# A change to a kernel

A Trainium2 kernel in raw Bass. Each change is traced through the code before it is run; then its result is given, and at the end why.

## The inputs

From the reference program:

~~~python
D_MODEL = 1024
BATCH = 1
SEQ = 256
DEPTH = 2
DEC_BATCH = 8
DEC_SEQ = 1
PAST_LEN = 1024
PAGE_SIZE = 128
HEAD_DIM = 64
DSWA_GROUPS = ((128, 1), (512, 4), (2048, 16))
HEADS_PER_GROUP = 2
A_HEADS = HEADS_PER_GROUP * len(DSWA_GROUPS)
A_WIDTH = A_HEADS * HEAD_DIM
A_OUT = HEADS_PER_GROUP * HEAD_DIM
CONV_WIDTH = 384
CONV_K = 3
C_HEADS = 4
C_DK = 64
C_DV = 64
C_WIDTH = C_HEADS * C_DK
CHUNK = 64
N_BRANCH = 3
D_FF = 4 * D_MODEL
ROPE_THETA = 10000.0
EPS = 1e-6
NEG_BIG = -1e30
LB_FLOOR = 1e-30
IN_COLS = 3 * A_WIDTH + 3 * CONV_WIDTH + 4 * C_WIDTH + N_BRANCH * D_MODEL
kernel_name = 'hybrid_dilated_conv_hgrn2_step'
_drawn_inputs = setup_inputs
def setup_inputs(seed: int = 0) -> dict:
    key = jax.random.key(seed)
    ks = jax.random.split(key, 24)
    d = D_MODEL
    def nrm(k, shape, scale=1.0):
        return jax.random.normal(k, shape, jnp.float32) * scale
    def kv_shape(win):
        return (DEPTH, DEC_BATCH, win, 2, HEADS_PER_GROUP, HEAD_DIM)
    return {
        'x_prompt': nrm(ks[0], (BATCH, SEQ, d)),
        'x_sample': nrm(ks[1], (DEC_BATCH, DEC_SEQ, d)),
        'cache_kv_w128': nrm(ks[2], kv_shape(DSWA_GROUPS[0][0])),
        'cache_kv_w512': nrm(ks[3], kv_shape(DSWA_GROUPS[1][0])),
        'cache_kv_w2048': nrm(ks[4], kv_shape(DSWA_GROUPS[2][0])),
        'state_conv': nrm(ks[5], (DEPTH, DEC_BATCH, CONV_K - 1, CONV_WIDTH)),
        'state_hgrn': nrm(ks[6], (DEPTH, DEC_BATCH, C_HEADS, C_DK, C_DV), 0.3),
        'w_in': nrm(ks[7], (DEPTH, d, IN_COLS), d ** -0.5),
        'b_gate': nrm(ks[8], (DEPTH, N_BRANCH * d), 0.1),
        'norm1': 1.0 + nrm(ks[9], (DEPTH, d), 0.05),
        'conv_w': nrm(ks[10], (DEPTH, CONV_K, CONV_WIDTH), CONV_K ** -0.5),
        'hgrn_lb': nrm(ks[11], (DEPTH, C_WIDTH), 0.5),
        'hgrn_norm': 1.0 + nrm(ks[12], (DEPTH, C_WIDTH), 0.05),
        'w_pa': nrm(ks[13], (DEPTH, A_OUT, d), A_OUT ** -0.5),
        'w_pb': nrm(ks[14], (DEPTH, CONV_WIDTH, d), CONV_WIDTH ** -0.5),
        'w_pc': nrm(ks[15], (DEPTH, C_WIDTH, d), C_WIDTH ** -0.5),
        'w_o': nrm(ks[16], (DEPTH, d, d), d ** -0.5),
        'norm2': 1.0 + nrm(ks[17], (DEPTH, d), 0.05),
        'w_up': nrm(ks[18], (DEPTH, d, D_FF), d ** -0.5),
        'w_down': nrm(ks[19], (DEPTH, D_FF, d), D_FF ** -0.5),
        'norm_f': 1.0 + nrm(ks[20], (d,), 0.05),
    }
def setup_inputs(seed=0):
    import zlib
    import numpy as np
    out = dict(_drawn_inputs(seed))
    spreads = {}
    factors = {'hgrn_norm': 2.861}
    for name, (base, spread) in spreads.items():
        noise = np.random.default_rng([zlib.crc32(name.encode()), seed]).standard_normal(out[name].shape)
        drawn = base * np.exp(spread * noise) if base else spread * noise
        out[name] = __import__('jax').numpy.asarray(drawn.astype(out[name].dtype))
    for name, factor in factors.items():
        out[name] = (out[name] * factor).astype(out[name].dtype)
    return out
~~~

## The kernel

This version passes the check below. Parts that the changes do not touch are left out, as marked.

~~~python
from contextlib import ExitStack
import numpy as np
import concourse.bass as bass
from concourse import mybir
F32 = mybir.dt.float32
F32R = mybir.dt.float32r
U32 = mybir.dt.uint32
ALU = mybir.AluOpType
ACT = mybir.ActivationFunctionType
AX_X = mybir.AxisListType.X
P = 128
D_MODEL, DEPTH, PROMPT, SAMPLES, PAST = 1024, 2, 256, 8, 1024
TOK = PROMPT + SAMPLES
KT = D_MODEL // P
HD = 64
HALF = P // 2
GROUPS = ((128, 1), (512, 4), (2048, 16))
NG = len(GROUPS)
# ... lines 19 to 26 left out
CT_Q, CT_K, CT_V, CT_HB, CT_GB, CT_GC, CT_CQ, CT_CF, CT_CI, CT_CO, CT_GATE = 0, 3, 6, 9, 12, 15, 18, 20, 22, 24, 26
N_GATE = 24
PAIR_ORDER = [10, 9, 11, 12, 0, 1, 2, 3, 4, 5, 6, 7, 8] + list(range(13, 25))
# ... lines 30 to 33 left out
U_IN, U_O, U_UP, U_DN, UNITS = 0, 58, 66, 98, 130
# ... lines 35 to 39 left out
O_IN, O_O, O_UP, O_DN, OUTS = 0, 50, 58, 90, 98
RING = 4
PAIRS = UNITS // 2
LEVELS = [1, 2, 4, 8, 16, 32, 64, 128]
TURNS = (
    ["norm1"]
    + ["values T", "sample values T"]
# ... lines 47 to 55 stand in the diff
    + [f"branch {m} {j}" for m in range(KT) for j in range(3)]
    + ["norm2"]
)
TURN = {name: i for i, name in enumerate(TURNS)}
BANK_TURNS = [len(TURNS[b::4]) for b in range(4)]
OTHER_SIGNAL = {f"branch {m} 2" for m in range(KT)}
READY_TURNS = [sum(name not in OTHER_SIGNAL for name in TURNS[b::4]) for b in range(4)]
# ... lines 63 to 66 left out
K_ONE, K_ID, K_BLK, K_COS, K_SIN, K_DIAG, K_HSEL = 0, 128, 256, 384, 648, 912, 936
# ... lines 68 to 72 left out
def trunk(nc, io):
    with ExitStack() as ctx:
        def sb(name, shape, dt=F32, stack=ctx):
            return stack.enter_context(nc.sbuf_tensor(name, shape, dt))
        def sem(name):
            return ctx.enter_context(nc.semaphore(name))
# ... lines 79 to 93 left out
        tok_std = sb("tok_std", [P, 2, 3])
        rstd = sb("rstd", [P, TOK])
# ... lines 96 to 131 left out
                att = sb("att", [P, 2, 4, P], stack=s)
# ... lines 133 to 152 left out
        a_full = sb("a_full", [P, RING, TOK])
# ... lines 154 to 160 left out
        ident = consts[:, K_ID:K_ID + P]
        ones = consts[:, K_ONE:K_ONE + P]
# ... lines 163 to 167 left out
        main = [ctx.enter_context(nc.psum_tensor(f"main{i}", [P, 512], F32)) for i in range(4)]
# ... lines 169 to 173 left out
        piece_landed = [sem(f"piece_landed{i}") for i in range(6)]
# ... lines 175 to 182 left out
        bank_taken = [sem(f"bank_taken{b}") for b in range(4)]
# ... lines 184 to 202 left out
        masked = sem("masked")
# ... lines 204 to 244 left out
        u_used = sem("u_used")
        a_hi_ready, a_ready = sem("a_hi_ready"), sem("a_ready")
        states_stored = sem("states_stored")
        stored = sem("stored")
        shifted = sem("shifted")
        y_out = sem("y_out")
        x_scaled = sem("x_scaled")
        last_square = sem("last_square")
        waits_over = sem("waits_over")
        def use_bank(pe, l, name):
            i = TURN[name]
            pe.wait_ge(bank_taken[i % 4], l * BANK_TURNS[i % 4] + i // 4 + 1)
            return small[i % 4]
        def done(ins, name):
            ins.then_inc(bank_ready[TURN[name] % 4], 1)
        def take(eng, l, name):
            b = TURN[name] % 4
            eng.wait_ge(bank_ready[b], l * READY_TURNS[b] + READY_INDEX[name])
            return small[b]
        def taken(ins, name):
            ins.then_inc(bank_taken[TURN[name] % 4], 1)
        def after_taken(eng, l, name):
            i = TURN[name]
            eng.wait_ge(bank_taken[i % 4], l * BANK_TURNS[i % 4] + i // 4 + 2)
        def wait_ends(eng):
            eng.sem_inc(waits_over, 1)
        def unit_done(eng, l, u):
            eng.wait_ge(w_used, l * UNITS + 4 + u + 1)
        def z_ready(eng, l, ct):
            eng.wait_ge(out_taken, l * OUTS + 4 + OUT_OF_CT[ct] + 1)
        def x_ready(eng, l, n, m=KT - 1):
            eng.wait_ge(out_taken, l * OUTS + 4 + (0, O_O + m + 1, O_DN + m + 1)[n])
        def stepper(eng, semaphore, l, total):
            count = [0]
            def step(ins):
                count[0] += 1
                ins.then_inc(semaphore, 1)
                eng.wait_ge(semaphore, l * total + count[0])
# ... lines 283 to 287 left out
        PIECES = [(0, slice(2 * i, 2 * i + 2)) for i in range(4)] + [(1, slice(4 * i, 4 * i + 4)) for i in range(2)]
        PIECE_DONE = {3: 2, 5: 4}
        def piece_source(i):
            p, ks = PIECES[i]
            first = PAIR_ORDER[p] * 2 * P
            return io["w_in"][bass.ds(0, 1), :, first:first + 2 * P].rearrange("a (k p) n -> p (a k) n", p=P)[:, ks, :]
        def piece_raw(i):
            p, ks = PIECES[i]
            return raw[:, raw_slot(p), ks, :]
        def piece_of(w, i):
            p, ks = PIECES[i]
            return w[:, 2 * p:2 * p + 2, ks, :].rearrange("p u k n -> p k u n")
        def square_of(k):
            return gates[:, 10 + k, :]
        def raw_landings(l, p):
            slots = [raw_slot(q) for q in range(PAIRS)]
# ... lines 304 to 309 stand in the diff
        block = ctx.enter_context(nc.Block())
        @block.sync
        def _(sp):
            for i in range(4):
                ks = slice(i * KT // 4, (i + 1) * KT // 4)
                sp.dma_start(x[:, ks, :], io["xT"].rearrange("(k p) t -> p k t", p=P)[:, ks, :]).then_inc(x_in[i], 16)
            def weights(p, src, first, k=KT):
                if first is not None:
                    sp.wait_ge(w_lo_ready, first)
# ... lines 319 to 322 left out
            def piece(i):
                sp.dma_start(piece_raw(i), piece_source(i)).then_inc(piece_landed[i], 16)
            def pair(l, p):
                first = l * UNITS + 2 * p
# ... lines 327 to 333 left out
            def store(dst, src, signal=stored):
                sp.dma_start(dst, src).then_inc(signal, 16)
# ... lines 336 to 346 left out
            for l in range(DEPTH):
# ... lines 348 to 469 left out
                with sp.Fori(0, 4) as i:
                    for kc in range(4):
                        p = U_DN // 2 + kc
                        weights(p, io["w_down"][bass.ds(l, 1), kc * D_MODEL:(kc + 1) * D_MODEL,
                                                   bass.ds(i * 2 * P, 2 * P)].rearrange(
# ... lines 475 to 484 stand in the diff
        @block.tensor
        def _(pe):
            def first_products():
                pe.wait_ge(setup_done, 1)
                for _ in range(WARM):
                    pe.matmul(small[3][:, 0:P], zeros[:, 0:P], zeros[:, 0:P], start=True, stop=True)
            def first_units():
                for i, (p, ks) in enumerate(PIECES):
                    us, ks = (2 * p, 2 * p + 1), range(ks.start, ks.stop)
# ... lines 494 to 502 left out
                    for u in us:
                        for k in ks:
                            mm = pe.matmul(main[u][:, 0:TOK], w_lo[:, u, k, :], h_hi[:, k, :], start=False,
# ... lines 506 to 508 left out
            def unit_lo_last(u, out):
# ... lines 510 to 514 left out
                for k in range(KT):
                    last = pe.matmul(out[:, 0:TOK], w_lo[:, u % RING, k, :], h_hi[:, k, :], start=False,
                                     stop=k == KT - 1)
                return last
            def unit(slot, out, rhs_hi, rhs_lo, k0, nk, wk0=0, start=True, stop=True, per_k=None):
                for k in range(nk):
# ... lines 521 to 526 left out
                    last = pe.matmul(out[:, 0:TOK], wl, rh, start=False, stop=stop and k == nk - 1)
# ... lines 528 to 532 left out
            def transposes(l, name, parts):
                bank = use_bank(pe, l, name)
                for col, src in parts:
                    k, n = src.shape[0], src.size() // src.shape[0]
                    mm = pe.transpose(bank[0:n, col:col + k], src, ident[0:k, 0:k])
# ... lines 538 to 571 left out
            def scores(l, j, gs):
                banks = [use_bank(pe, l, f"scores {h} {j}") for h in range(2)]
                qs, n = (slice(0, P), P) if j == 0 else (slice(P, 2 * P), PROMPT)
                for i, g in enumerate(gs):
                    for h in range(2):
                        rows = slice(h * HD, (h + 1) * HD)
                        mm = pe.matmul(banks[h][:, i * n:(i + 1) * n], z[rows, CT_Q + g, qs], z[rows, CT_K + g, 0:n],
                                       start=True, stop=True)
                        if g == gs[-1]:
                            done(mm, f"scores {h} {j}")
            def attend(l):
# ... lines 583 to 589 left out
                for g in range(NG):
                    for tb in range(2):
                        for h in range(2):
                            rows = slice(h * HD, (h + 1) * HD)
                            mm = pe.matmul(bank[rows, P:2 * P], kv_tm[:, tb, g, 1, rows],
# ... lines 595 to 607 left out
            def between(l, u):
# ... lines 609 to 618 left out
                if u == 17:
# ... lines 620 to 623 left out
                    for hp in range(2):
                        for h in range(2):
                            rows = slice(h * HD, (h + 1) * HD)
# ... lines 627 to 631 left out
                            mm = pe.matmul(bank[rows, c + P:c + 2 * P], v_tm[:, 1, hp, rows], att[:, h, hp * 2 + 1, :],
# ... lines 633 to 637 left out
                if u == 19:
                    pe.wait_ge(k_tm_ready, l + 1)
                    bank = use_bank(pe, l, "state")
                    for hp in range(2):
                        for h in range(2):
                            rows = slice(h * HD, (h + 1) * HD)
                            for tb in range(2):
                                mm = pe.matmul(bank[rows, hp * HD:(hp + 1) * HD], k_tm[:, tb, hp, rows],
                                               v_tm[:, tb, hp, rows], start=tb == 0, stop=tb == 1)
                    done(mm, "state")
# ... lines 648 to 660 stand in the diff
                    bank = use_bank(pe, l, "sample recurrence")
                    wait_ends(pe)
                    for hp in range(2):
                        for b in range(SAMPLES):
                            for h in range(2):
                                rows = slice(h * HD, (h + 1) * HD)
                                mm = pe.matmul(bank[rows, hp * SAMPLES + b:hp * SAMPLES + b + 1],
# ... lines 668 to 674 stand in the diff
                if u == 28:
                    pe.wait_ge(o_sq_ready, l + 1)
                    for hp in range(2):
# ... lines 678 to 690 stand in the diff
                    bank = use_bank(pe, l, name)
                    for g in range(NG):
                        pe.transpose(bank[0:16, g * P:g * P + P], sc[:, g, :, :].rearrange("p b h -> p (b h)"), ident)
                    for g in range(NG):
                        c = NG * P + g * SAMPLES
                        mm = pe.matmul(bank[0:16, c:c + SAMPLES], q_heads[:, g, :, :].rearrange("p b h -> p (b h)"),
# ... lines 697 to 709 left out
                if u == 37:
# ... lines 711 to 714 left out
                    for c in range(2):
                        for g, (win, dil) in enumerate(GROUPS):
                            n = min(BAND, PAST // dil)
                            for j in range(4):
                                b = c * 4 + j
                                mm = pe.matmul(bank[j * 32:j * 32 + 2, c * P:c * P + P], pr_s[0:n, g, b, :],
# ... lines 721 to 730 left out
            for l in range(DEPTH):
                for u, (kind, n) in enumerate(UNIT_KINDS):
# ... lines 733 to 750 left out
                    for j, (k0, nk) in enumerate(BRANCHES):
# ... lines 752 to 754 left out
                        mm = unit(slot(l, u), bank, y_hi, y_lo, k0, nk, wk0=k0)
# ... lines 756 to 759 left out
                for ms, k0, nk in (((0, 1), 0, early), ((0, 1), early, KT - early), (range(2, KT), 0, KT)):
                    for m in ms:
# ... lines 762 to 766 left out
                        mm = unit(slot(l, u), main[bank_of(l, O_O + m)], mix_hi, mix_lo, k0, nk, wk0=k0, start=k0 == 0,
# ... lines 768 to 798 left out
            token_blocks = (0, P, TOK - P)
            pe.wait_ge(sq_ready, DEPTH * 2 + 1)
            bank = use_bank(pe, DEPTH, TURNS[0])
# ... lines 802 to 815 stand in the diff
            def split_hi(l, u, k=KT, need=None, landed=None):
                act.wait_ge(raw_landed[raw_slot(u // 2)], (raw_landings(l, u // 2) if landed is None else landed) * 16)
                act.wait_ge(w_used, l * UNITS + u + 1 if need is None else need)
                act.activation(w_hi[:, slot(l, u), 0:k, :], raw_of(u, k), ACT.Copy).then_inc(w_hi_ready, 1)
            def piece_split_hi(i):
                act.wait_ge(piece_landed[i], 16)
                act.activation(piece_of(w_hi, i), piece_raw(i).rearrange("p k (u n) -> p k u n", u=2), ACT.Copy)\
                   .then_inc(piece_hi, 1)
                if i in PIECE_DONE:
                    act.wait_ge(piece_hi, i + 1)
                    act.sem_inc(w_hi_ready, 2)
            def norm_hi(l, n, k):
# ... lines 828 to 832 left out
                act.activation(h_hi[:, k, :], x[:, k, :], ACT.Copy, scale=cur[:, g + k:g + k + 1]).then_inc(h_hi_ready, 1)
# ... lines 834 to 843 left out
            def between(l, u, step, freed):
# ... lines 845 to 863 left out
                for at, i0, i1, c0, c1 in ((12, 0, 2, 0, 4), (13, 2, 4, 0, 4), (14, 0, 4, 4, 6)):
                    if u == at:
                        z_ready(act, l, CT_Q + c1 - 1)
                        for i in range(i0, i1):
                            own, other = (slice(n * HD // 2, (n + 1) * HD // 2) for n in (i, i ^ 1))
# ... lines 869 to 884 left out
                if u == 20:
                    act.wait_ge(stored, l * STORES * 16 + 16)
                    copy_bank(l, "sample q T", q_s[:, :, :].rearrange("p g c -> p (g c)"),
                              lambda b: b[0:SAMPLES, 0:NG * P], q_s_ready)
                    freed("sample q T", q_s_ready, l + 1)
                if u == 22:
                    for i, gs in ((0, slice(0, 2)), (1, slice(2, 3))):
                        n = 2 * P * (gs.stop - gs.start)
# ... lines 893 to 899 stand in the diff
                        freed(f"kv T {g}", kv_tm_ready, NG * l + g + 1)
                if u == 26:
# ... lines 902 to 908 left out
                if u == 28:
                    act.wait_ge(probs_ready, l + 1)
                    for h in range(2):
                        act.activation(probs[:, h, 0:NG * P], probs[:, h, 0:NG * P], ACT.Copy, scale=stat[:, h, 0:1])
                        ins = act.activation(probs[:, h, NG * P:9 * P], probs[:, h, NG * P:9 * P], ACT.Copy,
                                             scale=stat[:, h, 1:2])
                    ins.then_inc(weighed, 1)
                if u == 29:
                    for hp in range(2):
                        copy = f"head norm {hp}"
                        bank = take(act, l, copy)
# ... lines 920 to 926 stand in the diff
                            copy_bank(l, f"probs T {i}", probs_t[:, 4 * i:4 * i + nb, :].rearrange("p b c -> p (b c)"),
                                      lambda b: b[:, 0:nb * P], probs_t_ready)
                            freed(f"probs T {i}", probs_t_ready, l * 5 + i + 1)
# ... lines 930 to 933 left out
                if u == 37:
                    act.wait_ge(yb_ready, l + 1)
                    act.activation(y_hi[:, 1:4, :], z[:, CT_GB:CT_GB + 3, :], ACT.Copy).then_inc(y_hi_ready, 1)
                    act.wait_ge(yc_ready, 2 * l + 2)
                    act.activation(y_hi[:, 4:6, :], o_c[:, :, :], ACT.Copy).then_inc(y_hi_ready, 1)
                if u == 38:
                    copy_bank(l, "sample attend", s_att[:, :], lambda b: b[:, 0:2 * P], s_att_ready)
                    freed("sample attend", s_att_ready, l + 2)
                if u == 41:
                    act.wait_ge(ya_ready, l * 2 + 2)
# ... lines 944 to 952 stand in the diff
            act.wait_ge(gain_in, 16)
            for l in range(DEPTH):
                step, check_steps = stepper(act, act_step, l, ACT_STEPS)
                def freed(name, signal, value):
                    act.wait_ge(signal, value)
                    act.sem_inc(bank_taken[TURN[name] % 4], 1)
                if l == 0:
# ... lines 960 to 967 left out
                    act.dma_start(consts[:, K_ID:NCONST], io["consts"][:, K_ID:NCONST]).then_inc(consts_in, 16)
                    act.dma_start(levels[:, :], io["levels"]).then_inc(levels_in, 16)
# ... lines 970 to 982 left out
                for u, (kind, n) in enumerate(UNIT_KINDS):
                    if u == 8:
                        act.wait_ge(layer_params, l + 1)
                    if kind == "in":
                        between(l, n, step, freed)
                        first, gates_done = gates_done, max(gates_done, min(3 * (n - 34), n - 26))
# ... lines 989 to 1007 left out
                with act.Fori(0, FT // 4) as i:
                    for j in range(4):
                        act.wait_ge(out_taken, l * OUTS + i * 4 + 4 + O_UP + j + 1)
                        act.wait_ge(a_ready, l * FT + i * 4 + j + 1)
                        act.activation(a_full[:, j, :], u_relu[:, j, :], ACT.Square).then_inc(u_used, 1)
                        act.wait_ge(u_used, l * FT + i * 4 + j + 5)
                        act.activation(a_hi[:, bass.ds(i * 4 + j, 1), :].rearrange("p a t -> p (a t)"),
                                       a_full[:, j, :], ACT.Copy).then_inc(a_hi_ready, 1)
# ... lines 1016 to 1027 left out
            for k in range(KT):
                x_ready(act, DEPTH - 1, 2, k)
                act.activation((u_relu, a_full)[k // RING][:, k % RING, :], x[:, k, :], ACT.Copy, scale=cur[:, C_G1 + k:C_G1 + k + 1])\
                   .then_inc(x_scaled, 1)
# ... lines 1032 to 1037 stand in the diff
                dve.wait_ge(w_hi_ready, l * UNITS + u + 1 if ready is None else ready)
                dve.tensor_tensor(w_lo[:, slot(l, u), 0:k, :], raw_of(u, k), w_hi[:, slot(l, u), 0:k, :].bitcast(F32),
                                  ALU.subtract).then_inc(w_lo_ready, 1)
            def piece_split_lo(i):
                dve.wait_ge(piece_hi, i + 1)
                dve.tensor_tensor(piece_of(w_lo, i), piece_raw(i).rearrange("p k (u n) -> p k u n", u=2),
                                  piece_of(w_hi, i).bitcast(F32), ALU.subtract).then_inc(piece_lo, 1)
                if i in PIECE_DONE:
                    dve.wait_ge(piece_lo, i + 1)
                    dve.sem_inc(w_lo_ready, 2)
            def norm_lo(l, n, k):
                g = (C_G1, C_G2, C_G1)[n]
                dve.wait_ge(h_hi_ready, l * 2 * KT + n * KT + k + 1)
                dve.scalar_tensor_tensor(h_lo[:, k, :], x[:, k, :], cur[:, g + k:g + k + 1],
                                         h_hi[:, k, :].bitcast(F32), ALU.mult, ALU.subtract).then_inc(h_ready, 1)
# ... lines 1053 to 1094 left out
            for l in range(DEPTH):
                step, check_steps = stepper(dve, dve_step, l, DVE_STEPS)
                def norm_inverse(n):
                    dve.wait_ge(std_ready, l * 2 + n + 1)
                    step(dve.reciprocal(rstd[:, :], rstd[:, :]))
                def mask_first_levels():
                    dve.wait_ge(levels_in, 16)
                    dve.wait_ge(att_clear, l + 1)
                    own = levels[:, 0:P].unsqueeze(1).to_broadcast([P, 2, P])
                    last = levels[0:P - 1, P:P + HALF].unsqueeze(1).to_broadcast([P - 1, 2, HALF])
# ... lines 1105 to 1121 stand in the diff
                        bank = take(dve, l, name)
                        wait_ends(dve)
                        half = LEVELS[i - 1]
                        early, n, c = P - half, HALF // half, P + (i - 1) * HALF
                        dst = att[0:early, h, :, :].rearrange("p a (n s t) -> p a n s t", s=2, t=half)[:, :, :, 1, :]
                        mask = levels[0:early, c:c + HALF].rearrange("p (n t) -> p n t", n=n)
                        src = bank[0:early, 0:4 * HALF].rearrange("p (a n t) -> p a n t", a=4, n=n)
                        mask = mask.unsqueeze(1).to_broadcast([early, 4, n, half])
                        dve.copy_predicated(dst, mask.bitcast(U32), src).then_inc(masked, 1)
                        dve.wait_ge(masked, l * 20 + 8 + 2 * (i - 2) + h + 1)
                        dve.sem_inc(bank_taken[TURN[name] % 4], 1)
                def mask_scores(j):
                    at, n = ((0, NG * P), (NG * P, 2 * PROMPT), (NG * P + 2 * PROMPT, PROMPT))[j]
                    for h in range(2):
# ... lines 1136 to 1139 left out
                        dve.sem_inc(bank_taken[TURN[name] % 4], 1)
# ... lines 1141 to 1180 left out
                for at, (kind, u) in enumerate(UNIT_KINDS):
                    if kind == "br":
# ... lines 1183 to 1186 left out
                        for j in range(3):
# ... lines 1188 to 1193 left out
                            dve.tensor_tensor(gated[:, m % 2, j, :], bank[:, 0:TOK], gates[:, BRANCH_GATE[j] * KT + m, :],
                                              ALU.mult).then_inc(bank_taken[TURN[name] % 4], 1)
# ... lines 1196 to 1201 left out
                    if u == 3:
# ... lines 1203 to 1208 left out
                        for hp in range(2):
                            lb, om = cur[:, C_LB + hp:C_LB + hp + 1], cur[:, C_OM + hp:C_OM + hp + 1]
                            sg = z[:, CT_CF + hp, :]
                            dve.tensor_scalar(cum_f[:, hp, :], sg[:, 0:PROMPT], om, lb, ALU.mult, ALU.add)
                            dve.tensor_scalar(f_s[:, hp, :], sg[:, PROMPT:TOK], om, lb, ALU.mult, ALU.add)
                            ins = dve.tensor_scalar(kg[:, hp, :], kg[:, hp, :], om, None, ALU.mult)
# ... lines 1215 to 1222 stand in the diff
                        dve.wait_ge(halves_swapped, l * 8 + 8)
                        step(dve.tensor_tensor(swapped_qk, swapped_qk, sin.unsqueeze(1).to_broadcast([P, 6, TOK]), ALU.mult))
                    if u == 16:
                        step(dve.tensor_tensor(z[:, CT_Q:CT_V, :], z[:, CT_Q:CT_V, :],
                                               cos.unsqueeze(1).to_broadcast([P, 6, TOK]), ALU.mult))
                    if u == 17:
                        dve.wait_ge(v_rows_in, (l * 2 + 2) * 16)
                        ks = kg[:, :, PROMPT:TOK].rearrange("p h b -> p b h")
# ... lines 1231 to 1233 left out
                    if u == 18:
                        bank = take(dve, l, "recurrence")
                        dve.wait_ge(silu_ready, l + 1)
                        dve.tensor_copy(o_c[:, :, 0:PROMPT], bank[:, :].rearrange("p (h t) -> p h t", h=2))\
# ... lines 1238 to 1249 stand in the diff
                        dve.reduce_max(stat[:, :, 1:2], probs[:, :, NG * P:9 * P], AX_X, negate=True).then_inc(maxed, 1)
                    if u == 25:
                        bank = take(dve, l, "sample recurrence")
# ... lines 1253 to 1255 left out
                        dve.sem_inc(bank_taken[TURN["sample recurrence"] % 4], 1)
                        dve.sem_inc(state_s_used, 1)
# ... lines 1258 to 1267 left out
                        dve.reciprocal(z[:, CT_CI + hp, :], z[:, CT_CI + hp, :]).then_inc(o_inv, 1)
                    if u == 36:
                        bank = take(dve, l, "attend")
# ... lines 1271 to 1277 stand in the diff
                            new_sc[:, :, :].rearrange("p g b -> p (g b)"), bank[0:16, NG * P:NG * P + NG * SAMPLES],
                            SCALE, diag, ALU.mult, ALU.mult))
                        dve.sem_inc(bank_taken[TURN["sample scores T"] % 4], 1)
                        step(dve.reduce_sum(s_rows[:, NG * P:NG * P + NG], new_sc[:, :, :], AX_X))
                        dve.reduce_max(s_stat[:, 0:1], s_rows[:, :], AX_X, negate=True).then_inc(s_rows_ready, 1)
                    if u == 34:
# ... lines 1284 to 1286 left out
                        dve.tensor_tensor(new_sc[:, :, :], diag.rearrange("p (g b) -> p g b", g=NG),
                                          s_rows[:, NG * P:NG * P + NG].unsqueeze(2).to_broadcast([16, NG, SAMPLES]),
                                          ALU.mult).then_inc(s_probs, 1)
                    if u == 35:
                        dve.wait_ge(o_scaled, l + 1)
                        for hp in range(2):
                            dve.scalar_tensor_tensor(o_c[:, hp, :], o_c[:, hp, :],
                                                     cur[:, C_HN + hp:C_HN + hp + 1], z[:, CT_CO + hp, :],
                                                     ALU.mult, ALU.mult).then_inc(yc_ready, 1)
                    if u == 36:
# ... lines 1297 to 1302 left out
                        dve.sem_inc(bank_taken[TURN["sample probs T"] % 4], 1)
# ... lines 1304 to 1310 left out
                    if u == 40:
                        bank = take(dve, l, "sample attend T")
                        for h in range(2):
                            rows = slice(h * HD, (h + 1) * HD)
                            own = bank[rows, 0:2 * P].rearrange("p (c j m) -> p c j m", c=2, j=4)[:, :, :, h]
# ... lines 1316 to 1318 left out
                        dve.sem_inc(bank_taken[TURN["sample attend T"] % 4], 1)
                        dve.sem_inc(ya_ready, 1)
                    if u == 41:
                        dve.wait_ge(y_hi_ready, 3 * l + 3)
                        dve.tensor_tensor(y_lo[:, 0, :], y_a[:, :], y_hi[:, 0, :].bitcast(F32), ALU.subtract)\
# ... lines 1324 to 1329 stand in the diff
                step(dve.tensor_tensor(gated[:, s, 0, :], gated[:, s, 0, :], gated[:, s, 1, :], ALU.add))
                dve.wait_ge(mix_ready, l * KT + KT - 1)
# ... lines 1332 to 1349 left out
                with dve.Fori(0, FT // 4) as i:
                    for j in range(4):
# ... lines 1352 to 1358 left out
                        at = bass.ds(i * 4 + j, 1)
# ... lines 1360 to 1377 left out
            dve.wait_ge(out_taken, DEPTH * OUTS + 4)
            dve.tensor_tensor(rstd[:, :], x[:, KT - 1, :], x[:, KT - 1, :], ALU.mult).then_inc(last_square, 1)
            dve.wait_ge(std_ready, DEPTH * 2 + 1)
            dve.reciprocal(tok_std[:, 1, :], tok_std[:, 0, :]).then_inc(lb_step, 1)
            bank = take(dve, DEPTH, TURNS[1])
            for k in range(0, KT, 2):
                dve.wait_ge(x_scaled, k + 2)
                dve.tensor_tensor(x[:, k:k + 2, :], (u_relu, a_full)[k // RING][:, k % RING:k % RING + 2, :],
                                  bank[:, 0:TOK].unsqueeze(1).to_broadcast([P, 2, TOK]), ALU.mult).then_inc(y_out, 1)
        @block.gpsimd
        def _(pool):
# ... lines 1389 to 1400 left out
            def clear_early():
                pool.memset(att[:, :, :, :].rearrange("p a b c -> p (a b c)"), 0.0).then_inc(att_clear, 1)
                pool.memset(q_heads[:, :, :, :].rearrange("p a b c -> p (a b c)"), 0.0)
                pool.memset(k_lv[:, :, :, :].rearrange("p a h t -> p (a h t)"), 0.0)
            pool_start, _ = stepper(pool, pool_setup, 0, 0)
            clear_early()
            pool.memset(ones, 1.0).then_inc(ones_set, 1)
# ... lines 1408 to 1415 left out
            for l in range(DEPTH):
# ... lines 1417 to 1424 left out
                for i, half in enumerate(LEVELS, 1):
# ... lines 1426 to 1429 left out
                    if i == 1:
                        def late(t):
# ... lines 1432 to 1460 left out
                for h in range(2):
                    rows = slice(h * HD, (h + 1) * HD)
# ... lines 1463 to 1493 left out
                pool.tensor_tensor(z[:, CT_GB:CT_GB + 3, :], z[:, CT_GB:CT_GB + 3, :], z[:, CT_GC:CT_GC + 3, :],
                                   ALU.mult).then_inc(yb_ready, 1)
                pool.wait_ge(o_inv, 2 * l + 2)
                pool.tensor_tensor(o_c[:, :, :], o_c[:, :, :], z[:, CT_CI:CT_CI + 2, :], ALU.mult).then_inc(o_scaled, 1)
# ... lines 1498 to 1511 left out
                mix_half(KT - 2)
                squares(step, 1, lambda m: x_ready(pool, l, 1, m), lambda: take(pool, l, "norm1"))
                squares(step, 2, lambda m: x_ready(pool, l, 2, m), lambda: take(pool, l, "norm2"),
                        KT - 1 if l == DEPTH - 1 else KT)
                check_steps(2 if l == DEPTH - 1 else 0)
def constants():
    c = np.zeros((P, NCONST), np.float32)
    c[:, K_ID:K_ID + P] = np.eye(P)
    c[:, K_ONE:K_ONE + P] = 1.0
    for head in range(2):
        r = slice(head * HD, (head + 1) * HD)
# ... lines 1523 to 1545 left out
def level_masks():
    s, t = np.arange(P)[:, None], np.arange(P)[None, :]
    out = [s == t]
    for half in LEVELS[:-1]:
        late = (t[0] % (2 * half) >= half).nonzero()[0]
        out.append(((s // (2 * half) == t // (2 * half)) & (s % (2 * half) < half))[:, late])
    return np.concatenate(out, 1).astype(np.float32)
def kernel(x_prompt, x_sample, cache_kv_w128, cache_kv_w512, cache_kv_w2048, state_conv, state_hgrn,
# ... lines 1554 to 1580 left out
    for g, (win, _) in enumerate(GROUPS):
# ... lines 1582 to 1584 left out
    io = {n: nc.dram_tensor(f"in_{n}", a.shape, mybir.dt.from_np(a.dtype), kind="ExternalInput").ap()
          for n, a in arrays.items()}
    io |= {n: nc.dram_tensor(f"out_{n}", s, F32, kind="ExternalOutput").ap() for n, s in outs.items()}
    io["v_scratch"] = nc.dram_tensor("v_scratch", (SAMPLES, 2 * P), F32, kind="Internal").ap()
    io["q_scratch"] = nc.dram_tensor("q_scratch", (SAMPLES, NG * P), F32, kind="Internal").ap()
# ... lines 1590 to 1598 left out
~~~

## The check

Each version is built for the chip and then run in the instruction-level simulator with its race detector on. The run must end, and the outputs must be finite and agree with the reference within bounds. A version can fail by a data race, a semaphore race, a deadlock, NaN or inf, wrong values, a read of memory that it has not written, or a refusal by the build. The simulator fills memory that was never written with NaN and refuses most reads of bytes that still belong to an earlier tile.

## Change 1, to the kernel above

~~~diff
--- before.py
+++ after.py
@@ -47,9 +47,10 @@
     + [f"first levels {hp} {h}" for hp in range(2) for h in range(2)]
     + [f"level {i} {h}" for i in range(2, 9) for h in range(2)]
     + ["recurrence", "decayed keys T", "state"]
-    + ["sample q T", "sample kv T 0", "sample kv T 1"]
-    + ["scores 0 0", "scores 1 0", "scores 0 1", "scores 1 1", "scores 0 2", "scores 1 2"]
-    + ["sample recurrence", "kv T 0", "kv T 1", "kv T 2"]
+    + ["sample q T", "scores 0 0", "scores 1 0"]
+    + ["sample kv T 0", "sample kv T 1", "scores 0 1", "scores 1 1"]
+    + ["scores 0 2", "scores 1 2", "kv T 0"]
+    + ["sample recurrence", "kv T 1", "kv T 2"]
     + ["head norm 0", "head norm 1"]
     + [f"probs T {i}" for i in range(5)]
     + ["sample scores T", "attend", "sample probs T", "sample attend", "sample attend T"]
@@ -304,6 +305,9 @@
             return l * slots.count(raw_slot(p)) + slots[:p + 1].count(raw_slot(p)) - (raw_slot(p) in (raw_slot(0), raw_slot(1)))
         def raw_of(u, k=KT):
             return raw[:, raw_slot(u // 2), 0:k, (u % 2) * P:(u % 2) * P + P]
+        def store_y(eng, i):
+            ks = slice(i * KT // 4, (i + 1) * KT // 4)
+            eng.dma_start(io["yT"].rearrange("(k p) t -> p k t", p=P)[:, ks, :], x[:, ks, :]).then_inc(stored, 16)
         STORES, STATE_STORES = 10, 6
         WARM = 12
         SHIFTS = 56
@@ -475,10 +479,9 @@
                             "a (k p) n -> p (a k) n", p=P), l * UNITS + i * 8 + 2 * p + 2)
                         if kc < 3:
                             shift(l, 2, i * 2 + kc % 2, 512 + kc // 2 * 512, 512)
-            for i in range(4):
-                ks = slice(i * KT // 4, (i + 1) * KT // 4)
+            for i in (0, 2):
                 sp.wait_ge(y_out, i + 1)
-                store(io["yT"].rearrange("(k p) t -> p k t", p=P)[:, ks, :], x[:, ks, :])
+                store_y(sp, i)
             sp.wait_ge(stored, 16 + DEPTH * STORES * 16 + 4 * 16)
             sp.wait_ge(states_stored, 16 + DEPTH * STATE_STORES * 16)
             sp.wait_ge(shifted, DEPTH * SHIFTS * 16)
@@ -648,13 +651,15 @@
                 if u == 19:
                     pe.wait_ge(roped, l + 1)
                     transposes(l, "sample q T", [(g * P, z[:, CT_Q + g, PROMPT:TOK]) for g in range(NG)])
+                if u == 19:
+                    scores(l, 0, range(NG))
                 if u == 21:
                     z_ready(pe, l, CT_V + 2)
                     kvs = [z[:, (CT_K, CT_V)[kv] + g, PROMPT:TOK] for g in range(NG) for kv in range(2)]
                     transposes(l, "sample kv T 0", [(i * P, s) for i, s in enumerate(kvs[0:4])])
                     transposes(l, "sample kv T 1", [(i * P, s) for i, s in enumerate(kvs[4:6])])
-                for j, gs in enumerate((range(NG), (0, 1), (2,))):
-                    if u == 21 + j:
+                for at, j, gs in ((21, 1, (0, 1)), (23, 2, (2,))):
+                    if u == at:
                         scores(l, j, gs)
                 if u == 24:
                     pe.wait_ge(state_s_ready, l + 1)
@@ -668,7 +673,7 @@
                                                state_s[rows, b, hp, :], z[rows, CT_CQ + hp, PROMPT + b:PROMPT + b + 1],
                                                start=True, stop=True)
                     done(mm, "sample recurrence")
-                for at, g in ((24, 0), (28, 1), (28, 2)):
+                for at, g in ((23, 0), (28, 1), (28, 2)):
                     if u == at:
                         transposes(l, f"kv T {g}", [((tb * 2 + kv) * P, z[:, (CT_K, CT_V)[kv] + g, tb * P:tb * P + P])
                                                     for tb in range(2) for kv in range(2)])
@@ -678,13 +683,13 @@
                         bank = use_bank(pe, l, f"head norm {hp}")
                         done(pe.matmul(bank[:, 0:TOK], blk, z[:, CT_CF + hp, :], start=True, stop=True),
                              f"head norm {hp}")
-                for at, first, end in ((29, 0, 2), (30, 2, 4), (31, 4, 5)):
+                for at, first, end in ((30, 0, 4), (32, 4, 5)):
                     if u == at:
                         pe.wait_ge(weighed, l + 1)
                         for i in range(first, end):
                             transposes(l, f"probs T {i}", [((b % 4) * P, probs[:, b // 9, b % 9 * P:b % 9 * P + P])
                                                            for b in range(4 * i, min(4 * i + 4, 18))])
-                if u == 31:
+                if u == 32:
                     pe.wait_ge(s_scored, l + 1)
                     pe.wait_ge(q_heads_ready, l + 1)
                     name = "sample scores T"
@@ -802,14 +807,18 @@
             for b, t in enumerate(token_blocks):
                 pe.matmul(bank[:, b:b + 1], sq_sum[:, t:t + P], ones[:, 0:1], start=b == 0, stop=False)
             pe.wait_ge(last_square, 1)
-            for b, t in enumerate(token_blocks):
-                mm = pe.matmul(bank[:, b:b + 1], rstd[:, t:t + P], ones[:, 0:1], start=False, stop=b == 2)
+            rows = slice(P - 32, P)
+            pe.matmul(bank[rows, 2:3], rstd[:, TOK - 32:TOK], ones[:, 0:1], start=False, stop=False)
+            for b in range(2):
+                mm = pe.matmul(bank[:, b:b + 1], rstd[:, b * P:b * P + P], ones[:, 0:1], start=False, stop=b == 1)
             done(mm, TURNS[0])
             pe.wait_ge(lb_step, 8)
             bank = use_bank(pe, DEPTH, TURNS[1])
-            for b, c, n in ((0, 0, P), (1, 0, P), (2, P - SAMPLES, SAMPLES)):
-                mm = pe.matmul(bank[:, b * P:b * P + n], tok_std[:, 1, b:b + 1].to_broadcast([P, P]),
-                               ident[:, c:c + n], start=True, stop=True)
+            for b in range(2):
+                pe.matmul(bank[:, b * P:b * P + P], tok_std[:, 1, b:b + 1].to_broadcast([P, P]), ident,
+                          start=True, stop=True)
+            mm = pe.matmul(bank[:, 2 * P:TOK], tok_std[rows, 1, 2:3].to_broadcast([32, P]),
+                           ident[rows, P - SAMPLES:P], start=True, stop=True)
             done(mm, TURNS[1])
         @block.scalar
         def _(act):
@@ -893,7 +902,7 @@
                         copy_bank(l, f"sample kv T {i}", kv_s[:, gs, :, :].rearrange("p g k c -> p (g k c)"),
                                   lambda b: b[0:SAMPLES, 0:n], kv_s_ready)
                         freed(f"sample kv T {i}", kv_s_ready, 2 * l + i + 1)
-                for at, g in ((25, 0), (29, 1), (29, 2)):
+                for at, g in ((24, 0), (29, 1), (29, 2)):
                     if u == at:
                         copy_bank(l, f"kv T {g}", kv_tm[:, :, g, :, :],
                                   lambda b: b[:, :].rearrange("p (t k c) -> p t k c", t=2, k=2), kv_tm_ready)
@@ -920,7 +929,7 @@
                         act.activation(z[:, CT_CI + hp, :], bank[:, 0:TOK], ACT.Sqrt, bias=eps[:, 0:1])\
                            .then_inc(o_std, 1)
                         freed(copy, o_std, 2 * l + hp + 1)
-                for at, first, end in ((30, 0, 2), (31, 2, 4), (32, 4, 5)):
+                for at, first, end in ((31, 0, 4), (33, 4, 5)):
                     if u == at:
                         for i in range(first, end):
                             nb = min(4, 18 - 4 * i)
@@ -944,9 +953,8 @@
                     act.activation(y_hi[:, 0, :], y_a[:, :], ACT.Copy).then_inc(y_hi_ready, 1)
             def square(k):
                 act.activation(square_of(k), x[:, k, :], ACT.Square).then_inc(squared, 1)
-            act.dma_start(piece_raw(0), piece_source(0)).then_inc(piece_landed[0], 16)
             act.dma_start(cur[:, C_G1:C_G1 + KT], io["gain0"]).then_inc(gain_in, 16)
-            for i in range(1, 3):
+            for i in range(3):
                 act.dma_start(piece_raw(i), piece_source(i)).then_inc(piece_landed[i], 16)
             act.wait_ge(setup_done, 1)
             act.activation(std_probe[:, :], eps[:, :], ACT.Sqrt)
@@ -1032,6 +1040,9 @@
             bank = take(act, DEPTH, TURNS[0])
             act.activation(tok_std[:, 0, :], bank[:, 0:3], ACT.Sqrt, bias=eps[:, 0:1],
                            scale=1.0 / D_MODEL).then_inc(std_ready, 1)
+            for i in (1, 3):
+                act.wait_ge(y_out, i + 1)
+                store_y(act, i)
         @block.vector
         def _(dve):
             def split_lo(l, u, k=KT, ready=None):
@@ -1105,17 +1116,20 @@
                     parts = [(hp, h, f"first levels {hp} {h}") for hp in range(2) for h in range(2)]
                     def source(name):
                         return small[TURN[name] % 4][:, 0:2 * (P + HALF)].rearrange("p (b c) -> p b c", b=2)
-                    for hp, h, name in parts:
-                        take(dve, l, name)
-                        wait_ends(dve)
-                        dve.copy_predicated(att[:, h, hp * 2:hp * 2 + 2, :], own.bitcast(U32), source(name)[:, :, 0:P])                           .then_inc(masked, 1)
-                    dve.wait_ge(masked, l * 20 + 4)
-                    for i, (hp, h, name) in enumerate(parts):
-                        late = att[:, h, hp * 2:hp * 2 + 2, :].rearrange("p b (n s) -> p b n s", s=2)[0:P - 1, :, :, 1]
-                        wait_ends(dve)
-                        dve.copy_predicated(late, last.bitcast(U32), source(name)[0:P - 1, :, P:P + HALF]).then_inc(masked, 1)
-                        dve.wait_ge(masked, l * 20 + 5 + i)
-                        dve.sem_inc(bank_taken[TURN[name] % 4], 1)
+                    for hp in range(2):
+                        own_parts = parts[hp * 2:hp * 2 + 2]
+                        for _, h, name in own_parts:
+                            take(dve, l, name)
+                            wait_ends(dve)
+                            dve.copy_predicated(att[:, h, hp * 2:hp * 2 + 2, :], own.bitcast(U32),
+                                                source(name)[:, :, 0:P]).then_inc(masked, 1)
+                        for _, h, name in own_parts:
+                            late = att[:, h, hp * 2:hp * 2 + 2, :].rearrange("p b (n s) -> p b n s", s=2)[0:P - 1, :, :, 1]
+                            dve.wait_ge(masked, l * 20 + hp * 4 + h + 1)
+                            dve.copy_predicated(late, last.bitcast(U32), source(name)[0:P - 1, :, P:P + HALF])                               .then_inc(masked, 1)
+                        for _, h, name in own_parts:
+                            dve.wait_ge(masked, l * 20 + hp * 4 + h + 3)
+                            dve.sem_inc(bank_taken[TURN[name] % 4], 1)
                 def mask_level(i):
                     for h in range(2):
                         name = f"level {i} {h}"
@@ -1215,8 +1229,6 @@
                         step(ins)
                         dve.sem_inc(decays, 1)
                         dve.sem_inc(kg_ready, 1)
-                    if u == 9:
-                        mask_first_levels()
                     if 10 <= u < 16:
                         mask_level(u - 8)
                     if u == 15:
@@ -1238,12 +1250,12 @@
                            .then_inc(o_ready, 1)
                         dve.wait_ge(o_ready, 2 * l + 1)
                         dve.sem_inc(bank_taken[TURN["recurrence"] % 4], 1)
-                    if u == 22:
+                    if u == 20:
                         dve.wait_ge(bands_in, 16)
                         dve.wait_ge(k_tm_ready, l + 1)
                         mask_scores(0)
                         dve.reduce_max(stat[:, :, 0:1], probs[:, :, 0:NG * P], AX_X, negate=True).then_inc(maxed, 1)
-                    if u == 23:
+                    if u == 22:
                         mask_scores(1)
                     if u == 24:
                         mask_scores(2)
@@ -1271,7 +1283,7 @@
                         dve.tensor_copy(y_a[:, 0:PROMPT], bank[:, 0:PROMPT]).then_inc(ya_ready, 1)
                         dve.wait_ge(ya_ready, 2 * l + 1)
                         dve.sem_inc(bank_taken[TURN["attend"] % 4], 1)
-                    if u == 32:
+                    if u == 33:
                         bank = take(dve, l, "sample scores T")
                         dve.tensor_scalar(s_rows[:, 0:NG * P], bank[0:16, 0:NG * P], SCALE, None, ALU.mult)
                         step(dve.scalar_tensor_tensor(
@@ -1324,6 +1336,8 @@
                            .then_inc(y_ready, 1)
                     if at > 0 and at != 3 and (l, at) != (0, 4):
                         split_lo(l, at + 3, BT if at + 3 < U_O and UNIT_KINDS[at + 3][0] == "br" else KT)
+                    if u == 8:
+                        mask_first_levels()
                 s = (KT - 1) % 2
                 for j in range(3):
                     after_taken(dve, l, f"branch {KT - 1} {j}")
~~~

### Trace

1. Hunks in order.
 - TURNS: reorders indices 24 to 36, hence the banks and the bank_taken and bank_ready counts.
 - `store_y`: new helper, stores x to yT, +16 on `stored`.
 - sync: stores y quarters 0 and 2 only.
 - PE `between`: scores 0 to u 19, scores 1 at 21, scores 2 at 23, kv T 0 to 23, probs T to 30 and 32, sample scores T to 32.
 - PE tail: narrower matmuls on rows 96..127.
 - ACT: kv T 0 at 24, probs T at 31 and 33, piece 0 DMA after gain0, y quarters 1 and 3.
 - DVE: `mask_first_levels` per hp, called at the end of iteration 8; mask_scores at 20, 22, 24; sample scores T at 33.

2. Indices. norm1 0, values 1 and 2, first levels 3..6, levels 7..20, recurrence 21, decayed keys T 22, state 23. New: sample q T 24, scores x 0 25/26, sample kv T 27/28, scores x 1 29/30, scores x 2 31/32, kv T 0 33, sample recurrence 34, kv T 1/2 35/36, head norms 37/38. The old list also ends at 36, with the same names, so the later turns and BANK_TURNS are unchanged. READY_TURNS counts names per bank and none of the moved names is in OTHER_SIGNAL.

3. Does PE use turns in ascending order, as `use_bank` needs? u 19: state 23, then q T 24, then scores 25/26 (printed after it). u 21: 27, 28, then 29/30. u 23: scores 31/32 precede the kv T loop, so 33 follows. u 24: 34. u 28: 35, 36, then 37, 38. u 30: 39..42. u 32: 43, then 44. Ascending everywhere printed. The calls for attend and later stand in unprinted lines or at u 37.

4. Who frees each bank before its next turn?
 - 25 (bank 1) needs 21, freed by DVE at 18. 26 (bank 2) needs 22, decayed keys; its freeing line is left out, but PE already waits `k_tm_ready` at u 19.
 - 27 (bank 3) needs 23, as before at u 21. 28 (bank 0) needs 24, freed by ACT at 20.
 - 29/30 need 25/26, freed by DVE `mask_scores(0)` at 20. DVE there waits `bands_in`, `k_tm_ready` and the scores that PE issued at 19. No loop back to PE 21.
 - 31 needs 27 and 32 needs 28, freed by ACT at 22. 33 (bank 1) needs 29, and 34 (bank 2) needs 30, both freed by DVE at 22.
 - 35 needs 31, 36 needs 32: DVE at 24. 37 needs 33: ACT at 24. 38 needs 34: DVE at 25.
 - 39 and 40 need 35 and 36: ACT at 29. 41 and 42 need 37 and 38: ACT head norms at 29. PE asks at 30.
 - 43 needs 39 and 44 needs 40: ACT at 31. PE asks at 32.
 Each release sits at a lower unit than the request.

5. Could the weight ring close a cycle? DVE at iteration `at` performs `split_lo(l, at + 3)`, so a DVE stall at 20 has already delivered unit 22, and PE at 19 needs no more. At 33, DVE waits on PE at 32, with unit 35 split. ACT at 33 waits on probs T 4 from PE 32; `split_hi` for unit u waits for unit u-4 used. Attend's PE placement is not printed; it waits for ACT's copy of probs T 4, which depends only on PE 32. If attend stands at 32, PE waits for ACT at 33, whose earlier splits need only unit 32 used. Nothing printed makes a cycle.

6. Are the operands of scores 0 ready at u 19? They read z CT_Q+g and CT_K+g. `pe.wait_ge(roped, l + 1)` stands directly ahead, and the rotation's cos multiply works on `z[:, CT_Q:CT_V, :]`, both q and k. V is not read. At u 23, kv T 0 reads V, covered by `z_ready(pe, l, CT_V + 2)` at 21.
 The two heads write banks 1/2, 1/2 and 3/0: the two row tiles do not share a bank here; the Trainium skill (PSUM page) says that different row tiles are not able to access the same bank at the same time.

7. Are earlier writes to probs and kv_tm safe against aliases? `att` lives in an inner stack, so reuse of memory is possible. mask_scores(0) keeps its `k_tm_ready` wait, and its take implies that PE finished recurrence, decayed keys and state, all earlier in PE order. kv T 0 at 23 no longer implies that the sample recurrence is over. The allocation lines are left out; no printed line shows kv_tm over state_s. This remains unseen.

8. `mask_first_levels` counts, base l*20. hp 0: own copies give 1, 2; late h waits for 1, 2; late gives 3, 4; releases wait for 3, 4. hp 1: own 5, 6; waits 5, 6; late 7, 8; releases wait for 7, 8. Total 8, and mask_level waits start at 8 + 1. One engine raises `masked` in order. The late copy overwrites odd columns of the same att block only after its own copy is complete, and a bank is released after both reads.
 Does the missing `wait_ends` before the late copy matter? It only raises `waits_over`; the late copy has its own `masked` wait, and the bank's ready wait was ended before the own copy. No ordering rests on it. Whether a builder rule does is not shown.

9. The call moved to the end of iteration 8. It follows split_lo(11) and precedes iteration 9, whose printed start held the old call. A "br" entry numbered m 0..7 cannot equal 8. The call comes no later in DVE's stream, so PE sees no later release.

10. Tail sums. The sq_sum matmuls cover columns 0..2, starting with start=True on b 0, which clears the bits of all four quadrants; b 1 and 2 set theirs. New: `bank[rows, 2:3]` with `rstd[:, TOK - 32:TOK]`, tokens 232..263. Column 2 holds token 136+p, so p 96..127 is 232..263: match. Bits are set, so it adds. M=32 at partition 96 is a legal column tile. Rows 0..95 of column 2 lack the last square but stay finite. `done` is on the last matmul, and matmuls complete in order.

11. Tail broadcast. lhsT `tok_std[96:128, 1, 2]` over [32, 128], rhs `ident[96:128, 120:128]`, N=8: column n gives tok_std[120+n], token 256+n. Output columns 256..263. Right, and K=32 at partition 96 is a legal row tile. Could it collide in the bank with the preceding full-array matmul? Those use overlapping row groups, so they are not disjoint row tiles running side by side. A later start=True clears bits, not data. The incomplete rows 0..95 are never read.

12. Stores. y_out reaches i+1 after x tiles 2i and 2i+1. sync takes 0 and 2, ACT 1 and 3, each with its wait. `stored` ends at 16 + 320 + 64 and sync waits for that full total, so mixed queues cannot meet it early. Earlier `stored` waits come before y exists. Every `piece_landed[i]` still has one producer, so moving piece 0 behind gain0 changes time only.

13. ACT counts: `kv_s_ready`, `kv_tm_ready` and `probs_t_ready` keep their order of increments (kv T 0,1,2; probs 0..4), so `freed` values stand. `maxed` is still raised for `stat[:, :, 0:1]` first.

14. Weighing. Turn order, releases, counts and tail indices all agree. The riskiest new access is PE's `bank[rows, 2:3]` accumulation, closed by the start=True matmul on b 0 followed by the full column write. Residual doubt is hidden aliasing and the dropped `wait_ends`. The forecast is a pass.

Verdict before the run: it passes the check (chance of passing: 80 in 100).

### Result

The version passed the check. It also gave the right result on a Trainium2 chip.

## Why change 1 passed

A near version failed with a data race:

~~~text
PsumBankConflict: PSUM bank conflict (core 0): DVE READ(small1) and the earlier Activation READ(small1) both use PSUM bank 5, partitions 0-31, and nothing orders them: the earlier instruction is Activation instruction #607 and engine DVE is only synchronized with Activation instructions through #606.
Prior Instruction I-7481 : ACT Activation wait:S[bank_ready1]>=35 out=[dt.float32@rstd_set:[[264, 128], [1, 264]]] in=[dt.float32@small1_set:[[512, 128], [1, 264]], 0, 1, 0] func=ActivationFunctionType.Copy  update:S[inverse_copied]++1
[cut]
~~~

From that version to this one:

~~~diff
--- before.py
+++ after.py
@@ -249,6 +249,5 @@
         stored = sem("stored")
         shifted = sem("shifted")
-        y_out, y_out_pool = sem("y_out"), sem("y_out_pool")
-        inverse_copied = sem("inverse_copied")
+        y_out = sem("y_out")
         x_scaled = sem("x_scaled")
         last_square = sem("last_square")
@@ -1042,8 +1041,6 @@
             act.activation(tok_std[:, 0, :], bank[:, 0:3], ACT.Sqrt, bias=eps[:, 0:1],
                            scale=1.0 / D_MODEL).then_inc(std_ready, 1)
-            bank = take(act, DEPTH, TURNS[1])
-            act.activation(rstd[:, :], bank[:, 0:TOK], ACT.Copy).then_inc(inverse_copied, 1)
             for i in (1, 3):
-                act.wait_ge((y_out, y_out_pool)[i // 3], (2, 1)[i // 3])
+                act.wait_ge(y_out, i + 1)
                 store_y(act, i)
         @block.vector
@@ -1398,5 +1395,5 @@
             dve.reciprocal(tok_std[:, 1, :], tok_std[:, 0, :]).then_inc(lb_step, 1)
             bank = take(dve, DEPTH, TURNS[1])
-            for k in range(0, KT - 2, 2):
+            for k in range(0, KT, 2):
                 dve.wait_ge(x_scaled, k + 2)
                 dve.tensor_tensor(x[:, k:k + 2, :], (u_relu, a_full)[k // RING][:, k % RING:k % RING + 2, :],
@@ -1532,8 +1529,4 @@
                         KT - 1 if l == DEPTH - 1 else KT)
                 check_steps(2 if l == DEPTH - 1 else 0)
-            pool.wait_ge(inverse_copied, 1)
-            pool.wait_ge(x_scaled, KT)
-            pool.tensor_tensor(x[:, KT - 2:KT, :], a_full[:, RING - 2:RING, :],
-                               rstd[:, :].unsqueeze(1).to_broadcast([P, 2, TOK]), ALU.mult).then_inc(y_out_pool, 1)
 def constants():
     c = np.zeros((P, NCONST), np.float32)
~~~

The change holds because every printed turn keeps a freed bank and a single reading engine at a time. The reordered turns 24 to 36 stay ascending on PE. For example, turns 29 and 30 wait for `mask_scores(0)`, now at `u == 20`, and PE asks for those banks at unit 21.

In the tail, PE fills the bank of `TURNS[1]` ("values T", index 1, so `small1`), and one `done` releases it. Only DVE takes it, with `bank = take(dve, DEPTH, TURNS[1])`, and its loop `for k in range(0, KT, 2)` makes all four products.

The near version let ACT take the same bank and copy it to `rstd` for a Pool product. For this bank both engines waited only for PE's signal. DVE's `std_ready` wait likely covers ACT only through #606, the Sqrt, while the copy is #607. The message names the pair: DVE READ and Activation READ of `small1`, bank 5, partitions 0-31.

The deciding rule comes from the message and the PSUM page: two engines on one bank and quadrant must be ordered, reads against reads included. This version drops ACT's copy and Pool's product, and ACT's last waits use `y_out` alone.

The trace in hindsight. The forecast was right. Steps 2 to 4 decide the turn order and releases, steps 10 and 11 the tail indices, and step 12 the stores (16 + 320 + 64 = 400). One sentence of step 11 is too wide: the incomplete rows 0..95 of column 2 are read by ACT's Sqrt over `bank[:, 0:3]` and by DVE's reciprocal of `tok_std[:, 0, :]`. The last broadcast matmul, which takes `tok_std[rows, 1, 2:3]`, leaves them out, so they do not reach y. None asks which engines read `small1` after PE's last `done`, the place where the near version failed. Steps 3, 4, 5 and 7 rest partly on left-out lines: attend's placement, the releases of turns 22 and 23, the allocations. The pass settles, for the tested runs, the doubts over hidden aliasing and the dropped `wait_ends`; the chip's right result also supports step 11's inference about the K=32 matmul in a shared bank.

To carry over. When a change to a kernel's tail splits work over engines, list every engine that reads each PSUM bank after the producer's signal; two engines that read one bank and quadrant after the same signal still need an order between them.
